# A change to a kernel

A Trainium2 kernel in raw Bass. Each change is traced through the code before it is run; then its result is given, and at the end why.

## The inputs

From the reference program:

~~~python
D_MODEL = 1024
BATCH = 1
SEQ = 1024
DEPTH = 1
GRID_W = 64
CTX_LEN = 256
EPS = 1e-6
ROPE_THETA = 10000.0
Q_BLOCK = 128
BRANCH_WIDTH = D_MODEL // 2
N_BRANCH = 3
DA_HEADS = 4
DA_V_DIM = BRANCH_WIDTH // DA_HEADS
DA_QK_DIM = DA_V_DIM // 2
POOL_WINDOWS = (2, 4, 8, 16)
POOL_GROUPS = 4
POOL_GROUP = BRANCH_WIDTH // POOL_GROUPS
WA_HEAD_DIM = 64
WA_HEADS = BRANCH_WIDTH // WA_HEAD_DIM
WA_KV_HEADS = 2
WA_GROUP = WA_HEADS // WA_KV_HEADS
WA_WINDOW = 128
WA_BLOCK = 128
D_FF = ((8 * D_MODEL + 3 * 256 - 1) // (3 * 256)) * 256
IN_SPLITS = (
    DA_HEADS * 2 * DA_QK_DIM,
    DA_HEADS * 2 * DA_QK_DIM,
    DA_HEADS * DA_V_DIM,
    BRANCH_WIDTH,
    WA_HEADS * WA_HEAD_DIM,
    WA_KV_HEADS * WA_HEAD_DIM,
    WA_KV_HEADS * WA_HEAD_DIM,
    N_BRANCH * D_MODEL,
)
kernel_name = 'hybrid_diffattn_pool_swa_adaln_block'
_drawn_inputs = setup_inputs
def setup_inputs(seed: int = 0) -> dict:
    key = jax.random.key(seed)
    ks = jax.random.split(key, 17)
    def nrm(k, shape, s):
        return jax.random.normal(k, shape, jnp.float32) * s
    return {
        'x': nrm(ks[0], (BATCH, SEQ, D_MODEL), 1.0),
        'c': nrm(ks[1], (BATCH, D_MODEL), 1.0),
        'ctx': nrm(ks[2], (BATCH, CTX_LEN, D_MODEL), 1.0),
        'c_ctx': nrm(ks[3], (D_MODEL,), 1.0),
        'w_ada': nrm(ks[4], (DEPTH, D_MODEL, 6 * D_MODEL), 0.5 * D_MODEL ** -0.5),
        'b_ada': nrm(ks[5], (DEPTH, 6 * D_MODEL), 0.02),
        'norm_g': 1.0 + nrm(ks[6], (DEPTH, 4, D_MODEL), 0.02),
        'w_in': nrm(ks[7], (DEPTH, D_MODEL, IN_WIDTH), D_MODEL ** -0.5),
        'da_lambda': nrm(ks[8], (DEPTH, 4, DA_QK_DIM), 0.1),
        'da_subln_g': 1.0 + nrm(ks[9], (DEPTH, DA_V_DIM), 0.02),
        'pool_w': nrm(ks[10], (DEPTH, POOL_GROUPS, POOL_GROUP, POOL_GROUP), POOL_GROUP ** -0.5),
        'pool_scale': 1.0 + nrm(ks[11], (DEPTH, BRANCH_WIDTH), 0.02),
        'wa_sink': nrm(ks[12], (DEPTH, WA_HEADS), 0.5),
        'w_branch': nrm(ks[13], (DEPTH, N_BRANCH, BRANCH_WIDTH, D_MODEL), BRANCH_WIDTH ** -0.5),
        'w_out': nrm(ks[14], (DEPTH, D_MODEL, D_MODEL), D_MODEL ** -0.5),
        'w_ffn_in': nrm(ks[15], (DEPTH, D_MODEL, 2 * D_FF), D_MODEL ** -0.5),
        'w_ffn_out': nrm(ks[16], (DEPTH, D_FF, D_MODEL), D_FF ** -0.5),
    }
def setup_inputs(seed=0):
    import zlib
    import numpy as np
    out = dict(_drawn_inputs(seed))
    spreads = {}
    factors = {'norm_g': 4.145, 'da_lambda': 5.024, 'da_subln_g': 8.0, 'pool_scale': 8.0, 'wa_sink': 8.0}
    for name, (base, spread) in spreads.items():
        noise = np.random.default_rng([zlib.crc32(name.encode()), seed]).standard_normal(out[name].shape)
        drawn = base * np.exp(spread * noise) if base else spread * noise
        out[name] = jnp.asarray(drawn.astype(out[name].dtype))
    for name, factor in factors.items():
        out[name] = (out[name] * factor).astype(out[name].dtype)
    return out
~~~

## The kernel

This version passes the check below. Parts that the changes do not touch are left out, as marked.

~~~python
import math
from contextlib import ExitStack
import numpy as np
import concourse.bass as bass
from concourse import mybir
F32 = mybir.dt.float32
F32R = mybir.dt.float32r
BF16 = mybir.dt.bfloat16
ALU = mybir.AluOpType
ACT = mybir.ActivationFunctionType
AX = mybir.AxisListType
P = 128
# ... lines 13 to 15 left out
TOK = SEQ + CTX
KC = D // P
TL = SEQ // P
TT = TOK // P
HALF = 512
NH = SEQ // HALF
GRID_W = 64
# ... lines 23 to 34 left out
FC = D_FF // P
# ... lines 36 to 40 left out
def parts_product(pe, out, stat, mov, first, last):
# ... lines 42 to 44 left out
    return pe.matmul(out, sl, mh, start=False, stop=last)
class Chain:
    def __init__(self, eng, sem, base=0):
        self.eng, self.sem, self.base, self.n = eng, sem, base, 0
    def did(self, ins):
        ins.then_inc(self.sem, 1)
        self.n += 1
    def settle(self):
        self.eng.wait_ge(self.sem, self.base + self.n)
    def link(self, ins):
        self.did(ins)
        self.settle()
def prepare(nc, sem, banks, io, keep):
# ... lines 58 to 60 left out
    UN = [(c, k) for c in range(3) for k in range(KC)]
    with ExitStack() as ctx:
        sb = lambda n, s, d=F32: ctx.enter_context(nc.sbuf_tensor(n, s, d))
        xt = sb("xt", [P, TT, D])
# ... lines 65 to 80 left out
        ss = sb("ss", [P, TT])
        rs = sb("rs", [P, TT])
# ... lines 83 to 87 left out
        turned, full_ready, hi_ready, dve = sem("pr_turned"), sem("pr_full"), sem("pr_hi"), sem("pr_dve")
# ... lines 89 to 113 left out
        def _(pe):
# ... lines 115 to 125 left out
            for u, (c, k) in enumerate(UN):
# ... lines 127 to 131 left out
                mm.then_inc(turned, 1)
        @block.scalar
        def _(act):
            act.wait_ge(small_in, 96)
            act.activation(econd[:], cond[:], ACT.Exp, scale=-1.0).then_inc(e_ready, 1)
            act.wait_ge(lam_dots, 1)
            act.activation(lamd[:, 2:4], lamd[:, 0:2], ACT.Exp).then_inc(lam_exp, 1)
            for t in range(TT):
# ... lines 140 to 148 left out
            for u, (c, k) in enumerate(UN):
                w = len(CH[c]) * P
                act.wait_ge(turned, u + 1)
# ... lines 152 to 154 left out
                act.activation(full[:, u % 4, 0:w], banks[u % 4][:, 0:w], ACT.Identity, scale=A[:, k, i:i + 1],
# ... lines 156 to 167 left out
        def _(v):
# ... lines 169 to 173 left out
            v.tensor_tensor(silu[:].rearrange("p k c -> p c k"), cond[:], econd[:], ALU.mult).then_inc(silu_ready, 1)
            ch.link(v.tensor_tensor(keep["silu_x"][:], cond[:, 0, :], econd[:, 0, :], ALU.mult))
            for i in range(2):
                ins = v.tensor_tensor_reduce(out=lamp[:, i, :], in0=lamv[:, 2 * i, :], in1=lamv[:, 2 * i + 1, :],
                                             scale=1.0, scalar=0.0, op0=ALU.mult, op1=ALU.add,
# ... lines 179 to 181 left out
            ch.did(v.scalar_tensor_tensor(out=neg_lam[:], in0=lamd[:, 3:4], scalar=-LAM_INIT, in1=lamd[:, 2:3],
                                          op0=ALU.add, op1=ALU.subtract))
            ch.link(v.tensor_scalar(sub_g[:], sub_g[:], 1.0 - LAM_INIT, None, ALU.mult))
            for c in range(3):
                a, b = CH[c][0], CH[c][-1] + 1
                v.wait_ge(sq_done, b)
                v.tensor_scalar(ss[:, a:b], ss[:, a:b], 1.0 / D, EPS, ALU.mult, ALU.add).then_inc(mean_ready, 1)
                v.wait_ge(rs_ready, c + 1)
                ch.link(v.reciprocal(rs[:, a:b], rs[:, a:b]))
                for t in CH[c]:
                    v.tensor_scalar(xt[:, t, :], xt[:, t, :], rs[:, t:t + 1], None, ALU.mult).then_inc(xn_ready, 1)
# ... lines 193 to 196 left out
            for i in range(2):
                ch.did(v.tensor_tensor(mod[:, :, i], banks[4][:, i:4 * KC:2], ada_b[:, 0:2 * KC], ALU.add))
            ch.settle()
            for i in range(2):
                v.scalar_tensor_tensor(out=A[:, :, i], in0=mod[:, KC:2 * KC, i], scalar=1.0, in1=norm_g[:, 0, :],
                                       op0=ALU.add, op1=ALU.mult).then_inc(ab_ready, 1)
# ... lines 203 to 208 left out
def project(nc, sem, banks, io, keep):
    h_hi, h_lo, ident = keep["h_hi"], keep["h_lo"], keep["ident"]
    with ExitStack() as ctx:
# ... lines 212 to 224 left out
        turned, st_ready, dve = sem("pj_turned"), sem("pj_st"), sem("pj_dve")
# ... lines 226 to 230 left out
        def tiles(kind):
            return TL if kind == "q" else TT
        LOOP_KINDS, LAST_KINDS = ("kv", "kv"), ("kv", "q")
        LAST = 2
        def item(it, j, t):
            return (it * 2 + j) * TT + t
        def uses(it, j, t):
            return (it * 2 + j) * (TT // 2) + t // 2
# ... lines 239 to 241 left out
        def _(sp):
            sp.dma_start(cosT[:], io["cosT"]).then_inc(table_in, 16)
            sp.dma_start(sinT[:], io["sinT"]).then_inc(table_in, 16)
            def turn(it, kinds, stacks, more):
                for j, kind in enumerate(kinds):
# ... lines 247 to 249 left out
                    for t in range(tiles(kind)):
                        col, units, has_v = content(kind, t)
# ... lines 252 to 267 left out
        def _(pe):
            def accumulate(it, j, t, kind):
                col, units, has_v = content(kind, t)
                bank = banks[(2 * j + t) % 4]
                pe.wait_ge(raw_ready, item(it, j, t) + 1)
                for k in range(KC):
                    if t == 0:
                        pe.wait_ge(w_lo_ready, it * 2 * KC + (j * KC + k + 1))
                    mm = parts_product(pe, bank[:, col:GW], (h_hi[:, k, t * P:(t + 1) * P], h_lo[:, k, t * P:(t + 1) * P]),
                                       (w_hi[j][:, k, col:GW], w_lo[j][:, k, col:GW]), k == 0, k == KC - 1)
                mm.then_inc(acc_done, 1)
            def turn_units(it, j, t, kind):
                col, units, has_v = content(kind, t)
# ... lines 281 to 285 left out
                mm.then_inc(turned, 1)
# ... lines 287 to 294 left out
            pe.sem_inc(turned, CR)
# ... lines 296 to 299 left out
        def _(act):
            def weight_hi(group, slot, k, landed):
                act.wait_ge(w_in[slot], landed)
                act.activation(w_hi[slot][:, k, :], w_raw[slot][:, k, :], ACT.Copy).then_inc(w_hi_ready, 1)
            def copy_units(it, j, t, kind):
                col, units, has_v = content(kind, t)
                act.wait_ge(turned, item(it, j, t) + 1 + CR)
# ... lines 307 to 309 left out
                ins = act.activation(st[t % 2][:, 0:n, :], banks[b][:, 0:n * P].rearrange("p (u n) -> p u n", n=P), ACT.Copy)
                if units > 4:
                    ins = act.activation(st[t % 2][:, 4:units, :],
                                         banks[b + 1][:, 0:(units - 4) * P].rearrange("p (u n) -> p u n", n=P), ACT.Copy)
                ins.then_inc(st_ready, 1)
            def turn(it, kinds, more):
                todo = [(j, t, kind) for j, kind in enumerate(kinds) for t in range(tiles(kind))]
                for i, (j, t, kind) in enumerate(todo):
                    col, units, has_v = content(kind, t)
# ... lines 319 to 321 left out
                    act.activation(raw[t % 2][:, col:GW], banks[(2 * j + t) % 4][:, col:GW], ACT.Copy).then_inc(raw_ready, 1)
# ... lines 323 to 328 left out
            act.sem_inc(raw_ready, 4)
            act.sem_inc(st_ready, CR)
            for s in range(2):
                act.sem_inc(st_out[s], 16)
                act.sem_inc(v_out[s], 16)
# ... lines 334 to 351 left out
        def _(v):
            def cut_tile(ch, it, j, t, kind):
                col, units, has_v = content(kind, t)
                src, c = raw[t % 2], cut[t % 2]
                v.wait_ge(raw_ready, item(it, j, t) + 1 + 4)
                v.wait_ge(turned, item(it, j, t) + 1)
                x = src[:, col:col + units * HD].rearrange("p (u d) -> p u d", d=HD)
                if t < TL:
# ... lines 360 to 362 left out
                    ch.did(v.tensor_tensor(rot[:, 0:units, :], x, cs, ALU.mult))
                    ch.did(v.tensor_tensor(swp[:, 0:units, 0:HD:2], x[:, :, 1:HD:2], sn[:, :, 0:HD:2], ALU.mult))
                    ch.link(v.tensor_tensor(swp[:, 0:units, 1:HD:2], x[:, :, 0:HD:2], sn[:, :, 1:HD:2], ALU.mult))
                    x = rot[:, 0:units, :]
                    ch.link(v.tensor_tensor(x, x, swp[:, 0:units, :], ALU.add))
                ch.did(v.tensor_copy(c[:, 0:units, 0, :], x))
                ch.settle()
                v.tensor_tensor(c[:, 0:units, 1, :], x, c[:, 0:units, 0, :].bitcast(F32), ALU.subtract)\
                 .then_inc(cut_ready, 1)
            OWN = 2 * (5 * TL + (TT - TL))
            v.sem_inc(cut_ready, CR)
            weight_lo(v, 0, 0)
            v.wait_ge(table_in, 32)
            def turn(it, kinds):
                ch = Chain(v, dve, it * OWN)
# ... lines 378 to 381 left out
            with v.Fori(0, LAST) as it:
                assert turn(it, LOOP_KINDS) == OWN
            turn(LAST, LAST_KINDS)
def wide_product(pe, outs, stat, movs, first, last):
# ... lines 386 to 389 left out
    for out, (mh, ml) in zip(outs, movs):
        mm = pe.matmul(out, sl, mh, start=False, stop=last)
    return mm
def features(nc, sem, banks, io, keep):
    h_hi, h_lo, psum = keep["h_hi"], keep["h_lo"], keep["psum"]
    silu_x, A2, B2, gate_row = keep["silu_x"], keep["A2"], keep["B2"], keep["gate_row"]
    G = len(POOL_WINDOWS)
    TILES = G + 3 * KC
# ... lines 398 to 402 left out
    with ExitStack() as ctx:
# ... lines 404 to 487 left out
        def _(pe):
# ... lines 489 to 506 left out
            pe.sem_inc(acc_done, 2)
# ... lines 508 to 531 left out
        def _(act):
            def weight_hi(f, slot, landed):
                act.wait_ge(w_in[slot], landed)
                act.wait_ge(acc_done, f + 1)
                act.activation(w_hi[slot][:], w_raw[slot][:], ACT.Copy).then_inc(w_hi_ready, 1)
            def gate(f, slot):
# ... lines 538 to 543 left out
                act.sem_inc(taken, 1)
            act.sem_inc(taken, 2)
            for n in range(NH):
                act.sem_inc(gst_out[n], 16)
# ... lines 548 to 550 left out
            act.activation(pw_hi[:], pw[:], ACT.Copy).then_inc(pw_ready, 1)
            act.wait_ge(upad_clear, 1)
            for g in range(G):
# ... lines 554 to 556 left out
                act.activation(upad[:, PAD:PAD + SEQ], psum[:, 2 * HALF * (g % 2):2 * HALF * (g % 2 + 1)],
                               ACT.Copy).then_inc(u_ready, 1)
                act.wait_ge(u_ready, g + 1)
                act.sem_inc(taken, 1)
# ... lines 561 to 574 left out
        def _(pool):
            pool.wait_ge(w_lo_ready, 2)
            with pool.Fori(1, TILES // 2) as it:
# ... lines 578 to 580 left out
        def _(v):
# ... lines 582 to 584 left out
            ch.did(v.memset(upad[:, 0:PAD], 0.0))
            ch.did(v.memset(upad[:, PAD + SEQ:], 0.0))
            ch.link(v.memset(ones[:], 1.0))
            v.sem_inc(upad_clear, 1)
            v.sem_inc(piece_used, 2)
            v.wait_ge(pw_ready, 1)
            v.tensor_tensor(pw_lo[:], pw[:], pw_hi[:].bitcast(F32), ALU.subtract).then_inc(pw_ready, 1)
            def branch(g):
# ... lines 593 to 595 left out
                v.tensor_scalar(yb[:], psum[:, 4 * HALF:6 * HALF], pscale[:, g:g + 1], None, ALU.mult).then_inc(yb_ready, 1)
            for g, w in enumerate(POOL_WINDOWS):
# ... lines 598 to 605 left out
                ch.link(v.tensor_tensor(other[:, 0:SEQ], src[:, PAD - w // 2:PAD - w // 2 + SEQ], inv, ALU.mult))
                ch.link(v.tensor_tensor(other[:, 0:SEQ], other[:, 0:SEQ], upad[:, PAD:PAD + SEQ], ALU.subtract))
                v.sem_inc(u_used, 1)
# ... lines 609 to 615 left out
            with v.Fori(0, A_TURNS) as it:
                own = Chain(v, dve, it * (4 * (KC - 1)) + n0)
                for q in range(4):
                    out = acc[:].rearrange("p (a n) -> p a n", n=AC)[:, it * 4 + q, :]
                    v.wait_ge(piece_in[q % 2], it * 32 + 16 * (q // 2) + 16)
                    own.link(v.tensor_scalar(out, piece[q % 2][:, 0, :], silu_x[:, 0:1], None, ALU.mult))
                    for k in range(1, KC):
                        ins = v.scalar_tensor_tensor(out=out, in0=piece[q % 2][:, k, :], scalar=silu_x[:, k:k + 1], in1=out,
                                                     op0=ALU.mult, op1=ALU.add)
# ... lines 625 to 629 left out
            v.sem_inc(ada_ready, 1)
# ... lines 631 to 633 left out
            v.sem_inc(row_used, 1)
            fin.did(v.tensor_copy(B2[:], m2[:, 0:KC]))
            fin.did(v.scalar_tensor_tensor(out=A2[:], in0=m2[:, KC:2 * KC], scalar=1.0, in1=ngT[:, 2, :], op0=ALU.add,
                                           op1=ALU.mult))
            for i in range(2):
# ... lines 639 to 642 left out
                v.tensor_tensor(out, out, grow, ALU.mult).then_inc(row_used, 1)
# ... lines 644 to 664 left out
def diff(nc, sem, banks, io, keep):
    psum, ident, neg_lam, o, ss = keep["psum"], keep["ident"], keep["neg_lam"], keep["o"], keep["o_ss"]
    TILES = 2 * TL
    LAG_TURN, LAG_AV = 2, 3
    COLS = [(0, HALF), (HALF, HALF), (2 * HALF, TOK - 2 * HALF)]
    with ExitStack() as ctx:
        sb = lambda n, s, d=F32: ctx.enter_context(nc.sbuf_tensor(n, s, d))
        heads = [keep["head0"], (sb("q_st1", [P, 2, SEQ], F32R), sb("k_st1", [P, 2, TOK], F32R), sb("k_sw1", [P, 2, TOK], F32R),
                                 sb("val1", [P, TT, P]))]
# ... lines 674 to 676 left out
        at = [sb(f"at{b}", [P, TT, P]) for b in range(2)]
# ... lines 678 to 681 left out
        rec = sb("rec", [P, 4, 2])
# ... lines 683 to 685 left out
        a_ready, av_done, o_ready, sq_done, dve = sem("da_a"), sem("da_av"), sem("da_o"), sem("da_sq"), sem("da_dve")
        turned, free = ([sem(f"da_{n}{b}") for b in range(2)] for n in ("turned", "free"))
        RING = ("last", "low", "high")
        KEYS = {"low": range(0, 4), "high": range(4, 8), "last": range(8, TT)}
        STEPS = TILES + LAG_AV
        USES = (3 * TILES + 2) // 2
        def slot(it, i, what):
            n = 3 * (i - LAG_TURN) + RING.index(what)
            return n % 2, it * USES + n // 2
        block = ctx.enter_context(nc.Block())
        @block.sync
        def _(sp):
            load_head(io, sp, 1, heads[1], head_in[1])
            for j in range(2):
                sp.wait_ge(av_done, TL * (j + 1))
                load_head(io, sp, 2 + j, heads[j], head_in[j])
            sp.wait_ge(av_done, TL * 3)
            load_window_qk(io, sp, 0, window_buffers(keep), keep["qk_in"])
        @block.tensor
        def _(pe):
            def use(it, i, what):
                b, used = slot(it, i, what)
                pe.wait_ge(free[b], used + 1)
                return b, banks[6 + b]
            def scores(it, i):
                j, t = i // TL, i % TL
                if t == 0:
                    pe.wait_ge(head_in[j], 80 * it + 80)
                for s in range(2):
                    pe.wait_ge(exp_done[s], it * TILES + i + 1)
                    q = q_st[j][:, s, t * P:(t + 1) * P]
                    for c, (c0, w) in enumerate(COLS):
                        out = banks[3 * s + c][:, 0:w]
                        pe.matmul(out, q, k_st[j][:, s, c0:c0 + w], start=True, stop=False)
                        mm = pe.matmul(out, q, k_sw[j][:, s, c0:c0 + w], start=False, stop=True)
                    mm.then_inc(sc_done[s], 1)
            def turn(it, t, i, what):
                b, bank = use(it, i, what)
                for n, k in enumerate(KEYS[what]):
                    mm = pe.transpose(bank[:, n * P:(n + 1) * P], a[t % 2][:, k * P:(k + 1) * P], ident[:])
                return b, mm
            def products(t, bank):
                for k in range(TT):
                    mm = pe.matmul(bank[:, 2 * P:3 * P], at[t % 2][:, k, :], val[t // TL][:, k, :], start=(k == 0), stop=(k == TT - 1))
                return mm
            with pe.Fori(0, 2) as it:
                for i in range(STEPS):
                    t = i - LAG_TURN
                    if i < TILES:
                        scores(it, i)
                    if t >= 0:
                        if t < TILES:
                            pe.wait_ge(a_ready, it * TILES + t + 3)
                            b, mm = turn(it, t, i, "last")
                        else:
                            b, bank = use(it, i, "last")
                        if t >= 1:
                            for what in ("low", "high"):
                                bb, used = slot(it, i - 1, what)
                                pe.wait_ge(free[bb], used + 2)
                            mm = products(t - 1, banks[6 + b])
                            mm.then_inc(av_done, 1)
                            pe.wait_ge(av_done, it * TILES + t)
                            pe.sem_inc(turned[b], 1)
                        else:
                            mm.then_inc(turned[b], 1)
                    if 0 <= t < TILES:
                        for what in ("low", "high"):
                            b, mm = turn(it, t, i, what)
                            mm.then_inc(turned[b], 1)
                pe.sem_inc(turned[slot(it, STEPS - 1, "low")[0]], 1)
        @block.scalar
        def _(act):
            def exp(it, i, s):
                N = it * TILES + i
                act.wait_ge(neg_ready[s], N + 1)
                act.wait_ge(sc_done[s], N + 1)
                act.wait_ge(a_ready, N + 1)
                act.activation(e[i % 2][s][:], psum[:, 3 * s * HALF:3 * s * HALF + TOK], ACT.Exp, scale=SCALE,
                               bias=neg_m[:, i % 2, s:s + 1], accum_out=sums[:, i % 2, s:s + 1]).then_inc(exp_done[s], 1)
            def copy_out(it, i, what):
                b, used = slot(it, i, what)
                act.wait_ge(turned[b], used + 1)
# ... lines 769 to 774 stand in the diff
                act.wait_ge(sq_done, it * TILES + t + 1)
                act.activation(junk[:], o[:, bass.ds(col, 1), :].rearrange("p a n -> p (a n)"), ACT.Square,
                               accum_out=ss[:, bass.ds(col, 1)]).then_inc(sq_done, 1)
            act.sem_inc(sq_done, 1)
            for s in range(2):
                act.sem_inc(exp_done[s], 1)
            with act.Fori(0, 2) as it:
# ... lines 782 to 787 stand in the diff
                        copy_out(it, i, "high")
                    if i >= LAG_AV:
                        square(it, i - LAG_AV)
        @block.vector
        def _(v):
            def maximum(ch, it, i, s):
                v.wait_ge(sc_done[s], it * TILES + i + 1)
                ch.link(v.tensor_reduce(mx[:, s:s + 1], psum[:, 3 * s * HALF:3 * s * HALF + TOK], AX.X, ALU.max))
                v.tensor_scalar(neg_m[:, i % 2, s:s + 1], mx[:, s:s + 1], -SCALE, None, ALU.mult).then_inc(neg_ready[s], 1)
            def reciprocals(ch, it, i):
                for s in range(2):
                    v.wait_ge(exp_done[s], it * TILES + i + 2)
                ch.link(v.reciprocal(rec[:, i % 4, :], sums[:, i % 2, :]))
                ch.link(v.tensor_scalar(c1[:, i % 2:i % 2 + 1], rec[:, i % 4, 1:2], sums[:, i % 2, 0:1], neg_lam[:, 0:1],
                                        ALU.mult, ALU.mult))
            def combine(it, t):
                if t >= 2:
                    b, used = slot(it, t - 2 + LAG_TURN, "high")
# ... lines 806 to 836 stand in the diff
                        reciprocals(ch, it, i)
                v.sem_inc(free[slot(it, STEPS - 1, "low")[0]], 1)
                assert ch.n == OWN
def window(nc, sem, banks, io, keep):
    psum, ident, y_hi, y_lo = keep["psum"], keep["ident"], keep["y_hi"], keep["y_lo"]
    o_da, ss, sub_g = keep["o"], keep["o_ss"], keep["sub_g"]
    UN = 2 * TL
    BAND = 3 * P
    KEYS = CTX + BAND
    GROUPS = DA_HEADS * TL // 4
    with ExitStack() as ctx:
        sb = lambda n, s, d=F32: ctx.enter_context(nc.sbuf_tensor(n, s, d))
        q_st, k_st, k_sw = window_buffers(keep)
        val = sb("wval", [P, TT, HD])
        e = [[sb(f"we{b}{s}", [P, KEYS]) for s in range(2)] for b in range(2)]
        pt = [sb(f"wpt{b}", [P, 2, KEYS // P, P]) for b in range(2)]
        o = [sb(f"wo{b}", [P, 2, HD]) for b in range(2)]
        ident_r, mask_r = sb("ident_r", [P, P], F32R), sb("mask_r", [P, BAND], F32R)
        mask = sb("mask", [P, BAND])
        sink, nsink = sb("sink", [P, WA_HEADS]), sb("nsink", [P, WA_HEADS])
        mx, neg_m, sums, es, rec = (sb("wmx", [P, 2]), sb("wneg_m", [P, 2, 2]), sb("wsums", [P, 2, 2]), sb("wes", [P, 2, 2]),
                                    sb("wrec", [P, 4, 2]))
        y_in = [sb(f"y_in{j}", [P, SEQ]) for j in range(2)]
        const_in, qk_in, v_in, y_landed = sem("wa_const_in"), keep["qk_in"], sem("wa_v_in"), [sem(f"wa_y_in{j}") for j in range(2)]
        const_ready, yb_hi_ready, yb_lo_ready = sem("wa_const"), sem("wa_yb_hi"), sem("wa_yb_lo")
        ss_ready, root_ready, da_ready, da_turned, ya_hi_ready, ya_lo_ready = (
            sem(f"wa_{n}") for n in ("ss", "root", "da", "da_turned", "ya_hi", "ya_lo"))
        sc_done, neg_ready, exp_done = ([sem(f"wa_{n}{s}") for s in range(2)] for n in ("sc", "neg", "exp"))
        es_in_ready, es_ready, o_ready, yc_hi_ready, dve = (sem(f"wa_{n}") for n in ("es_in", "es", "o", "yc_hi", "dve"))
        turned, free = ([sem(f"wa_{n}{b}") for b in range(4)] for n in ("turned", "free"))
        def tiles_of(u):
            blk = u // 2
            return [0, 1] + [2 + b for b in range(max(blk - 1, 0), min(blk + 2, TL))]
        def squares(u):
            todo = [(s, k) for s in range(2) for k in range(len(tiles_of(u)))]
            return [todo[n:n + 4] for n in range(0, len(todo), 4)]
        STEPS = UN + 3
        ring = {}
        for i in range(STEPS):
            if 0 <= i - 2 < UN:
                ring["av", i - 2, 0] = len(ring)
            if 0 <= i - 1 < UN:
                for part in range(len(squares(i - 1))):
                    ring["turn", i - 1, part] = len(ring)
            if 0 <= i - 3 < UN:
                ring["out", i - 3, 0] = len(ring)
        assert len(ring) % 4 == 0
        PER_BANK = len(ring) // 4
        def slot(kv, what, u, part=0):
            n = ring[what, u, part]
            return n % 4, kv * PER_BANK + n // 4
        block = ctx.enter_context(nc.Block())
        @block.sync
        def _(sp):
            def load_v(kv):
                v = io["vals"][DA_HEADS].rearrange("t p (g d) -> g p t d", g=WA_KV)[kv]
                sp.dma_start(val[:, 2:TT, :], v[:, 0:TL, :]).then_inc(v_in, 16)
                sp.dma_start(val[:, 0:2, :], v[:, TL:TT, :]).then_inc(v_in, 16)
            sp.dma_start(mask[:], io["mask"]).then_inc(const_in, 16)
            sp.dma_start(sink[:], io["wa_sink"].to_broadcast([P, WA_HEADS])).then_inc(const_in, 16)
            load_v(0)
            for j in range(2):
                sp.dma_start(keep["b_raw"][j][:], io["w_br"][j]).then_inc(keep["b_in"][j], 16)
            for n in range(BC):
                if n >= 2:
                    sp.wait_ge(yb_lo_ready, n - 1)
                sp.dma_start(y_in[n % 2][:], io["yb"][n]).then_inc(y_landed[n % 2], 16)
            for s in range(2):
                sp.wait_ge(sc_done[s], UN)
            load_window_qk(io, sp, 1, (q_st, k_st, k_sw), qk_in)
            b, used = slot(0, "av", UN - 1)
            sp.wait_ge(turned[b], used + 1)
            load_v(1)
        QK_DMAS, V_DMAS = 16 * (8 + WA_GROUP), 16 * 2
        @block.tensor
        def _(pe):
            def use(kv, what, u, part=0):
                b, used = slot(kv, what, u, part)
                pe.wait_ge(free[b], used + 1)
                return b, banks[4 + b]
            def scores(kv, u):
                blk, pair = u // 2, u % 2
                if u == 0:
                    pe.wait_ge(qk_in, QK_DMAS * kv + QK_DMAS)
                band = tiles_of(u)[2]
                width = (len(tiles_of(u)) - 2) * P
                for s in range(2):
# ... lines 924 to 927 left out
                    out, at = banks[2 * s + 1][:, 0:width], slice(band * P, band * P + width)
                    pe.matmul(out, q, k_st[:, at], start=True, stop=False)
                    pe.matmul(out, q, k_sw[:, at], start=False, stop=False)
# ... lines 931 to 933 left out
            def turn(kv, u):
                for s in range(2):
                    pe.wait_ge(exp_done[s], kv * UN + u + 2)
                for part, todo in enumerate(squares(u)):
# ... lines 938 to 940 left out
                    mm.then_inc(turned[b], 1)
            def products(kv, u):
                if u == 0:
                    pe.wait_ge(v_in, V_DMAS * kv + V_DMAS)
                for part in range(len(squares(u))):
                    b, used = slot(kv, "turn", u, part)
                    pe.wait_ge(free[b], used + 2)
# ... lines 948 to 953 left out
                mm.then_inc(turned[b], 1)
            def out(kv, u):
                pe.wait_ge(o_ready, kv * UN + u + 1)
                b, bank = use(kv, "out", u)
                pe.transpose(bank[:, 0:P], o[u % 2][:].rearrange("p s d -> p (s d)"), ident[:]).then_inc(turned[b], 1)
# ... lines 959 to 967 left out
            with pe.Fori(0, WA_KV) as kv:
                for i in range(STEPS):
# ... lines 970 to 978 left out
        def _(act):
            def exp(kv, u, s):
# ... lines 981 to 984 left out
                if u >= 2:
                    b, used = slot(kv, "turn", u - 2, len(squares(u - 2)) - 1)
                    act.wait_ge(turned[b], used + 1)
                act.activation(e[u % 2][s][:, 0:keys], psum[:, 2 * s * HALF + CTX:2 * s * HALF + CTX + keys], ACT.Exp, scale=SCALE,
# ... lines 989 to 992 left out
            def copy_out(kv, u):
                b, used = slot(kv, "turn", u, 0)
                act.wait_ge(turned[b], used + 1)
                act.activation(pt[u % 2][:, 0, 0:4, :], banks[4 + b].rearrange("p (k n) -> p k n", n=P), ACT.Copy)\
                   .then_inc(free[b], 1)
            def output_hi(kv, u):
                b, used = slot(kv, "out", u)
                act.wait_ge(turned[b], used + 1)
                dst = y_hi[2][:, bass.ds(kv * 2 + u % 2, 1), u // 2 * P:(u // 2 + 1) * P].rearrange("p a q -> p (a q)")
                act.activation(dst, banks[4 + b][:, 0:P], ACT.Copy).then_inc(yc_hi_ready, 1)
# ... lines 1003 to 1005 left out
            act.activation(mask_r[:], mask[:], ACT.Copy).then_inc(const_ready, 1)
            act.activation(ident_r[:], ident[:], ACT.Copy).then_inc(const_ready, 1)
            for s in range(2):
                act.sem_inc(exp_done[s], 1)
            for g in range(GROUPS):
                act.wait_ge(da_turned, g + 1)
                act.activation(y_hi[0][:, g // NH, g % NH * HALF:(g % NH + 1) * HALF], banks[g % 4], ACT.Copy,
                               scale=sub_g[:, 0:1]).then_inc(ya_hi_ready, 1)
            for n in range(BC):
                act.wait_ge(y_landed[n % 2], 16 * (n // 2 + 1))
                act.activation(y_hi[1][:, n, :], y_in[n % 2][:], ACT.Copy).then_inc(yb_hi_ready, 1)
            with act.Fori(0, WA_KV) as kv:
                for i in range(STEPS):
# ... lines 1019 to 1021 left out
                    if 0 <= i - 1 < UN:
                        copy_out(kv, i - 1)
# ... lines 1024 to 1034 left out
        def _(v):
            def maximum(ch, kv, u, s):
# ... lines 1037 to 1039 left out
                v.tensor_scalar(neg_m[:, u % 2, s:s + 1], mx[:, s:s + 1], -SCALE,
                                nsink[:, bass.ds(kv * WA_GROUP + 2 * (u % 2) + s, 1)], ALU.mult, ALU.min)\
                 .then_inc(neg_ready[s], 1)
            def sinks(kv, u):
                for s in range(2):
                    v.wait_ge(neg_ready[s], kv * UN + u + 1)
                v.tensor_tensor(es[:, u % 2, :], neg_m[:, u % 2, :], sink[:, bass.ds(kv * WA_GROUP + 2 * (u % 2), 2)], ALU.add)\
                 .then_inc(es_in_ready, 1)
            def reciprocals(ch, kv, u):
# ... lines 1049 to 1052 left out
                ch.link(v.reciprocal(rec[:, u % 4, :], sums[:, u % 2, :]))
            def output(kv, u):
                b, used = slot(kv, "av", u)
                v.wait_ge(turned[b], used + 1)
                v.tensor_tensor(o[u % 2][:], banks[4 + b][:, 0:P].rearrange("p (s d) -> p s d", s=2),
                                rec[:, u % 4, :].unsqueeze(2).to_broadcast([P, 2, HD]), ALU.mult).then_inc(o_ready, 1)
                v.wait_ge(o_ready, kv * UN + u + 1)
                v.sem_inc(free[b], 1)
            def copy_out(kv, u, part):
                b, used = slot(kv, "turn", u, part)
                v.wait_ge(turned[b], used + 1)
                for n0, s, k0, cnt in split_runs(squares(u)[part]):
                    ins = v.tensor_copy(pt[u % 2][:, s, k0:k0 + cnt, :],
                                        banks[4 + b][:, n0 * P:(n0 + cnt) * P].rearrange("p (k n) -> p k n", n=P))
                ins.then_inc(free[b], 1)
            def output_lo(kv, u):
                b, used = slot(kv, "out", u)
                v.wait_ge(yc_hi_ready, kv * UN + u + 1)
                at = (slice(None), bass.ds(kv * 2 + u % 2, 1), slice(u // 2 * P, (u // 2 + 1) * P))
                v.tensor_tensor(y_lo[2][at].rearrange("p a q -> p (a q)"), banks[4 + b][:, 0:P],
                                y_hi[2][at].rearrange("p a q -> p (a q)").bitcast(F32), ALU.subtract).then_inc(free[b], 1)
            def normalise(g):
                out = o_da[:, 4 * g:4 * g + 4, :]
                v.tensor_tensor(out, out, ss[:, 4 * g:4 * g + 4].unsqueeze(2).to_broadcast([P, 4, P]), ALU.mult)\
                 .then_inc(da_ready, 1)
            ch = Chain(v, dve)
            v.tensor_scalar(ss[:], ss[:], 1.0 / DA_V, EPS, ALU.mult, ALU.add).then_inc(ss_ready, 1)
# ... lines 1080 to 1083 left out
            for g in range(GROUPS):
                v.wait_ge(ya_hi_ready, g + 1)
                at = (slice(None), g // NH, slice(g % NH * HALF, (g % NH + 1) * HALF))
                v.scalar_tensor_tensor(out=y_lo[0][at], in0=banks[g % 4], scalar=sub_g[:, 0:1], in1=y_hi[0][at].bitcast(F32),
                                       op0=ALU.mult, op1=ALU.subtract).then_inc(ya_lo_ready, 1)
# ... lines 1089 to 1091 left out
            ch.link(v.tensor_scalar(nsink[:], sink[:], -1.0, None, ALU.mult))
            for b in range(4):
                v.sem_inc(free[b], 1)
            OWN = 4 * UN
            with v.Fori(0, WA_KV) as kv:
                ch = Chain(v, dve, kv * OWN + 2)
                for i in range(STEPS):
# ... lines 1099 to 1104 left out
                    if 0 <= i - 1 < UN:
                        for part in range(1, len(squares(i - 1))):
                            copy_out(kv, i - 1, part)
# ... lines 1108 to 1111 left out
                assert ch.n == OWN
# ... lines 1113 to 1120 left out
def merge(nc, sem, banks, io, keep):
# ... lines 1122 to 1124 left out
    with ExitStack() as ctx:
# ... lines 1126 to 1166 left out
        def _(act):
            with act.Fori(0, TURNS) as it:
                for j in range(2):
                    act.wait_ge(w_in[j], it * 16 + 16)
                    act.wait_ge(acc_done, (it * 2 + j) * 3 + 1)
                    act.activation(w_hi[j][:], w_raw[j][:], ACT.Copy).then_inc(w_hi_ready, 1)
# ... lines 1173 to 1182 left out
        def _(v):
            v.sem_inc(taken, 4)
            v.sem_inc(acc_done, 7)
            for j in range(2):
                weight_lo(v, j, j)
            OWN = 4
            with v.Fori(0, TURNS // 2) as it:
                ch = Chain(v, dve, it * OWN)
                for q in range(4):
# ... lines 1192 to 1194 left out
                    for i in range(3):
                        r = (3 * q + i) % 4
                        v.wait_ge(acc_done, t * 3 + i + 8)
                        ins = v.tensor_tensor(out if i == 0 else tmp[:], psum[:, 2 * r * HALF:2 * (r + 1) * HALF],
                                              g[q % 2][:, i, :], ALU.mult)
# ... lines 1200 to 1206 left out
                assert ch.n == OWN
def residual(nc, sem, banks, io, keep):
    psum, ident, m, h_hi, h_lo = keep["psum"], keep["ident"], keep["m"], keep["h2_hi"], keep["h2_lo"]
    A2, B2, row = keep["A2"], keep["B2"], keep["gate_row"]
    with ExitStack() as ctx:
# ... lines 1212 to 1222 left out
        x_ready, xn_ready, turned, full_ready, h_ready, dve = (sem(f"rs_{n}") for n in ("x", "xn", "turned", "full", "h", "dve"))
# ... lines 1224 to 1245 left out
        def _(pe):
            def turn(t):
# ... lines 1248 to 1253 left out
                mm.then_inc(turned, 1)
# ... lines 1255 to 1270 left out
        def _(act):
            def cut_m(t):
                if t >= 2:
                    act.wait_ge(acc_done, t - 1)
                act.activation(m_hi[t % 2][:], m[:, :, t * P:(t + 1) * P], ACT.Copy).then_inc(m_hi_ready, 1)
            cut_m(0)
            for k in range(KC):
                act.wait_ge(w_in[k % 2], 16 * (k // 2 + 1))
                act.activation(w_hi[:, k, :], w_raw[k % 2][:], ACT.Copy).then_inc(w_hi_ready, 1)
            cut_m(1)
            for t in range(TL):
# ... lines 1282 to 1295 left out
                act.wait_ge(turned, t + 1)
                if t:
                    act.wait_ge(h_ready, t)
                for k in range(KC):
                    act.activation(full[:, k, :], banks[4 + 2 * (t % 2) + k // 4][:, (k % 4) * P:(k % 4 + 1) * P],
                                   ACT.Identity, scale=A2[:, k:k + 1], bias=B2[:, k:k + 1]).then_inc(full_ready, 1)
# ... lines 1302 to 1311 left out
        def _(v):
# ... lines 1313 to 1318 left out
            for t in range(TL):
# ... lines 1320 to 1322 left out
                v.tensor_scalar(ss[:, t % 2, 0:1], ss[:, t % 2, 0:1], 1.0 / D, EPS, ALU.mult, ALU.add).then_inc(mean_ready, 1)
                v.wait_ge(root_ready, 2 * t + 1)
                ch.link(v.reciprocal(root(0), root(0)))
                if t:
                    v.wait_ge(turned, t)
                ch.link(v.scalar_tensor_tensor(out=xn[:], in0=acc, scalar=root(0), in1=row[:], op0=ALU.mult, op1=ALU.mult))
                v.sem_inc(taken, 1)
# ... lines 1330 to 1332 left out
                v.tensor_scalar(ss[:, t % 2, 1:2], ss[:, t % 2, 1:2], 1.0 / D, EPS, ALU.mult, ALU.add).then_inc(mean_ready, 1)
# ... lines 1334 to 1336 left out
                v.tensor_scalar(xn[:], x[t % 2][:], root(1), None, ALU.mult).then_inc(xn_ready, 1)
                v.wait_ge(full_ready, KC * (t + 1))
                at = (slice(None), slice(None), slice(t * P, (t + 1) * P))
                ch.link(v.tensor_copy(h_hi[at], full[:]))
                v.tensor_tensor(h_lo[at], full[:], h_hi[at].bitcast(F32), ALU.subtract).then_inc(h_ready, 1)
def ffn_in(nc, sem, banks, io, keep):
# ... lines 1343 to 1345 left out
    with ExitStack() as ctx:
# ... lines 1347 to 1378 left out
        def _(act):
            def weight_hi(b, slot, landed):
                act.wait_ge(w_in[slot], landed)
                act.wait_ge(acc_done, b + 1)
                act.activation(w_hi[slot][:], w_raw[slot], ACT.Copy).then_inc(w_hi_ready, 1)
# ... lines 1384 to 1409 left out
        def _(v):
            v.sem_inc(f_ready, 4)
            v.sem_inc(acc_done, 2)
            for j in range(2):
                weight_lo(v, j, j)
            with v.Fori(0, TURNS) as it:
                for b in range(1, DEPTH, 2):
                    v.wait_ge(acc_done, it * DEPTH + b + 3)
                    for n in range(NH):
                        v.wait_ge(silu_ready, it * DEPTH + b + n)
                        v.tensor_tensor(f[:, it * 2 + b // 2, n * HALF:(n + 1) * HALF], banks[2 * b + n], act_g[n][:],
                                        ALU.mult).then_inc(f_ready, 1)
def ffn_out(nc, sem, banks, io, keep):
# ... lines 1423 to 1425 left out
    STEPS = NH * FC
    HEAD = (2, 3)
    LOOP = (FC - 4 - HEAD[0]) // BUFS, (FC - 4 - HEAD[1]) // BUFS
    with ExitStack() as ctx:
# ... lines 1430 to 1491 left out
        def _(pe):
# ... lines 1493 to 1499 left out
            def step(c, k, q):
# ... lines 1501 to 1505 left out
                if q == FC - 2:
# ... lines 1507 to 1512 left out
                    pe.sem_inc(acc_k, 2)
# ... lines 1514 to 1521 left out
        def _(act):
            def cut(c, k, q):
# ... lines 1524 to 1527 left out
                act.activation(w_hi[j][:], w_raw[S % 2][:], ACT.Copy).then_inc(w_hi_ready, 1)
                act.activation(f_hi[j][:], f[:, k, c * HALF:(c + 1) * HALF], ACT.Copy).then_inc(f_hi_ready, 1)
# ... lines 1530 to 1539 left out
            act.sem_inc(acc_k, BUFS)
# ... lines 1541 to 1556 left out
        def _(v):
# ... lines 1558 to 1563 left out
            def scale(c):
                v.wait_ge(row_in, 16)
                for t in range(T):
# ... lines 1567 to 1569 left out
                    v.tensor_scalar(one, one, 1.0 / D, EPS, ALU.mult, ALU.add).then_inc(mean_ready, 1)
# ... lines 1571 to 1574 left out
                    v.scalar_tensor_tensor(out=y[t][:], in0=psum[:, 2 * t * HALF:2 * (t + 1) * HALF], scalar=one, in1=row[:],
                                           op0=ALU.mult, op1=ALU.mult).then_inc(y_ready, 1)
            halves(v, cut, scale)
def tables():
# ... lines 1579 to 1581 left out
    col = np.tile(np.arange(GRID_W, dtype=f), rows)
    n_freq = HD // 4
    inv = (f(ROPE_THETA) ** (-np.arange(n_freq, dtype=f) / f(n_freq))).astype(f)
    ang = np.concatenate([row[:, None] * inv, col[:, None] * inv], axis=-1).astype(f)
# ... lines 1586 to 1621 left out
SCRATCH = {"stacks_da": [DA_HEADS, 4, P, TOK], "stacks_wa": [10, P, TOK], "vals": [DA_HEADS + 1, TT, P, P],
           "gates": [3, KC, P, SEQ], "yb": [BC, P, SEQ], "x_mid": [TL, P, D], "late_row": [1, D]}
def program(nc, io, upto=99):
    with ExitStack() as ctx:
# ... lines 1626 to 1632 left out
        banks = [psum[:, i * HALF:(i + 1) * HALF] for i in range(8)]
# ... lines 1634 to 1637 left out
        with ExitStack() as first:
# ... lines 1639 to 1649 left out
            keep["head0"] = [tensor(attention, n, shape, d, "right") for n, shape, d in
                             (("q_st0", [P, 2, SEQ], F32R), ("k_st0", [P, 2, TOK], F32R), ("k_sw0", [P, 2, TOK], F32R),
                              ("val0", [P, TT, P], F32))]
# ... lines 1653 to 1702 left out
~~~

## The check

Each version is built for the chip and then run in the instruction-level simulator with its race detector on. The run must end, and the outputs must be finite and agree with the reference within bounds. A version can fail by a data race, a semaphore race, a deadlock, NaN or inf, wrong values, a read of memory that it has not written, or a refusal by the build. The simulator fills memory that was never written with NaN and refuses most reads of bytes that still belong to an earlier tile.

## Change 1, to the kernel above

~~~diff
--- before.py
+++ after.py
@@ -769,6 +769,19 @@
                 tiles, t = KEYS[what], i - LAG_TURN
                 act.activation(at[t % 2][:, tiles[0]:tiles[-1] + 1, :],
                                banks[6 + b].rearrange("p (k n) -> p k n", n=P), ACT.Copy).then_inc(free[b], 1)
+            def copy_last(it, i):
+                b, used = slot(it, i, "last")
+                t = i - LAG_TURN
+                act.wait_ge(turned[b], used + 1)
+                if t >= 1:
+                    act.activation(o[:, bass.ds(it * TILES + (t - 1), 1), :].rearrange("p a n -> p (a n)"),
+                                   banks[6 + b][:, 2 * P:3 * P], ACT.Copy, scale=rec[:, (t - 1) % 4, 0:1]).then_inc(o_ready, 1)
+                if t < TILES:
+                    act.activation(at[t % 2][:, 8:TT, :], banks[6 + b][:, 0:2 * P].rearrange("p (k n) -> p k n", n=P), ACT.Copy)\
+                       .then_inc(free[b], 1)
+                else:
+                    act.wait_ge(o_ready, it * TILES + t)
+                    act.sem_inc(free[b], 1)
             def square(it, t):
                 col = it * TILES + t
                 act.wait_ge(o_ready, it * TILES + t + 1)
@@ -782,6 +795,9 @@
                 for i in range(STEPS):
                     if i < TILES:
                         exp(it, i, 0)
+                    if i >= LAG_TURN:
+                        copy_last(it, i)
+                    if i < TILES:
                         exp(it, i, 1)
                     if LAG_TURN <= i < TILES + LAG_TURN:
                         copy_out(it, i, "low")
@@ -806,31 +822,16 @@
                     v.wait_ge(turned[b], used + 1)
                 v.scalar_tensor_tensor(out=a[t % 2][:], in0=e[t % 2][1][:], scalar=c1[:, t % 2:t % 2 + 1],
                                        in1=e[t % 2][0][:], op0=ALU.mult, op1=ALU.add).then_inc(a_ready, 1)
-            def copy_out(ch, it, i):
-                b, used = slot(it, i, "last")
-                t = i - LAG_TURN
-                v.wait_ge(turned[b], used + 1)
-                if t < TILES:
-                    ch.did(v.tensor_copy(at[t % 2][:, 8:TT, :], banks[6 + b][:, 0:2 * P].rearrange("p (k n) -> p k n", n=P)))
-                if t >= 1:
-                    col = it * TILES + (t - 1)
-                    out = o[:, bass.ds(col, 1), :].rearrange("p a n -> p (a n)")
-                    v.tensor_scalar(out, banks[6 + b][:, 2 * P:3 * P], rec[:, (t - 1) % 4, 0:1], None, ALU.mult).then_inc(o_ready, 1)
-                    v.wait_ge(o_ready, it * TILES + t)
-                ch.settle()
-                v.sem_inc(free[b], 1)
             for b in range(2):
                 v.sem_inc(free[b], 1)
             v.sem_inc(a_ready, 2)
-            OWN = 5 * TILES
+            OWN = 4 * TILES
             with v.Fori(0, 2) as it:
                 ch = Chain(v, dve, it * OWN)
                 for i in range(STEPS):
                     if i < TILES:
                         maximum(ch, it, i, 0)
                         maximum(ch, it, i, 1)
-                    if i >= LAG_TURN:
-                        copy_out(ch, it, i)
                     if 1 <= i < TILES + 1:
                         combine(it, i - 1)
                     if i < TILES:
~~~

### Trace

1. Hunks in order. (a) New ACT function `copy_last`: reads banks 6/7, writes `o` and `at[..., 8:TT]`, reads `rec`, waits `turned[b]`, increments `o_ready` and `free[b]`. (b) The ACT loop calls it between `exp(it, i, 0)` and `exp(it, i, 1)`. (c) The Vector `copy_out` is removed with its waits on `turned[b]`, on `o_ready` and its `settle`. (d) `OWN` goes from `5 * TILES` to `4 * TILES`. (e) The Vector call is removed from the step loop. The line `v.sem_inc(free[slot(it, STEPS - 1, "low")[0]], 1)` after that loop stays.

2. Numbers. TL = 8, TILES = 16, STEPS = 19 (i = 0..18), USES = 50 // 2 = 25. The ring index is n = 3(i - 2) + {last 0, low 1, high 2}, bank number b = n % 2, used = 25·it + n // 2.

3. `OWN`. Per tile the Vector chain has two `maximum` links and two `reciprocals` links, so 4·16 = 64. The removed `ch.did` accounted for the fifth. `assert ch.n == OWN` holds and the base `it * OWN` agrees.

4. Operands of `copy_last`. ScalarE may read PSUM and write SBUF in fp32; the scale is a `[P, 1]` SBUF operand. The source `0:2P` seen as (k n) gives k = 2, which matches `8:TT` with TT = 10. The operands are legal.

5. Is `rec` written before ACT reads it? At step i, ACT reads `rec[(t-1) % 4]`, with t = i - 2. Vector links `reciprocals` for tile t-1, then issues `combine(t-1)`, which raises `a_ready`. PE waits `it * TILES + t + 3` (when t = 16 its wait for `it * TILES + 18` at step 17 serves), then raises `turned[b]`, on which ACT waits. For i = 3, tile 0 is covered by PE's wait on a_ready 4. The read is ordered.

6. Is `rec` overwritten too early? Vector writes `rec[i % 4]` at step i; its old tile i-4 is read by ACT at step i-1. `reciprocals(i)` waits `exp_done[s] >= it*16 + i + 2`, that is exp(i) done. The exps of step i follow `copy_last(i-1)` on ACT, whose queue is strict FIFO. For i = 4, tile 0 was read at step 3, before exp(4). This closes.

7. `at[t % 2][:, 8:TT]`: its old reader is `products(t-2)`, issued by PE at step i-1. ACT's wait on `turned[b]` for last(i) comes from PE after that product; matmuls complete in order. The new reader, `products(t)` at step i+1, waits for high(i) to be freed. high(i) has the same bank as last(i) and could be used only after last(i) was freed. This closes in the middle of a turn.

8. Could ACT now deadlock, having `copy_last(i)` in front of `exp(i, 1)`? PE at step i needs exp(i-1) for its scores, combine(i-2) for `turn`, and free low/high(i-1). ACT issued all of the exps and frees among these in step i-1 or earlier, and combine(i-2) needs only exp(i-2) and earlier turns. `square(it, i-3)` waits for o_ready of tile t-1, which `copy_last(i)` has issued. The last trip, i = 18, has t = 16: the `else` branch waits o_ready 16·it + 16, which its own activation supplies. No cycle is found.

9. `free[b]` inside `copy_last`: the `o` activation reads the bank first, and the later `at` copy carries the increment. FIFO order on ACT covers the earlier read. At t = 0 only the copy runs, with one increment. At t = 16, `sem_inc` follows the `o_ready` wait. There is one increment per use, as before.

10. Waits that went with the removed block. At i = 18 Vector used to wait `turned[0]` for last(18) (n = 48, used 24). PE gives that only after its waits for low(17) (n = 46, bank 0) and high(17) (n = 47, b = 1, used 23, so `free[1] >= 25`). Hence the final increment of `free[1]` (slot low(18), n = 49, b = 1) came after every real release and every PE wait of that turn. What holds it back now?

11. Vector's tail after the change: step 15 does the maxima, combine(14) and reciprocals(15); step 16 does only `combine(it, 15)`, which waits for high(15), n = 41, b = 1, used 20: `turned[1] >= 21` in turn 0. Steps 17 and 18 contain nothing. The next instruction is `v.sem_inc(free[1], 1)`. No wait for steps 16, 17 or 18 remains before it.

12. By hand in turn 0, bank 1. Uses are n = 1, 3, ..., 41 high(15), 43 low(16), 45 last(17), 47 high(17). `free[1]` starts at 1. PE at low(16) waits `free[1] >= 22`: 21 releases through n = 41. PE at last(17) waits `free[1] >= 23`, meant to be the release of n = 43 by ACT. If ACT has released only through n = 41, the count is 22; Vector's early increment makes it 23. The wait is met without ACT's release of low(16).

13. Is there a hidden order from `a_ready`? At step 17 PE waits `a_ready >= 18`, which is combine(15). That makes Vector's tail reachable just then; it does not tie ACT's `copy_out(16, "low")` to anything. Vector may even increment before PE's wait for 22, since combine(15) only needs high(15) turned, not released; then value 22 could come with n = 41 still unread. Two engines now feed one semaphore whose waits either increment can satisfy.

14. Consequence in memory: PE transposes last(17) into bank 7 columns 0:2P while ACT may still read low(16) from bank 7, which is also a bank conflict. The `free[1] >= 25` wait before `products(15)` at step 18 can likewise pass with high(17) unreleased. These accesses come after the wrongly met wait.

15. Forecast. Operands, counts, `rec`, `at` and progress all hold. The fault is the remaining Vector increment of `free[1]`, which lost the waits that put it at the end of the turn. It is unordered with ACT's releases and PE's waits on every schedule, whereas the bank overlap depends on timing and follows the wait. A semaphore race is expected as the first report, with a data race on bank 7 as the second candidate.

Verdict before the run: it fails with a semaphore race (chance of passing: 5 in 100).

### Result

The version failed with a semaphore race.

~~~text
SemaphoreRace: PE (I-5440) waits for semaphore $185 da_free1 >= 22, which can be met by Activation (I-5990) (incremented it to 22) and also by DVE (I-6525) (incremented it to 23): on hardware the wait may pass after either.
~~~

## Trying a fix

Step 13 found it: the wait `da_free1 >= 22` is PE's at low(16), counting ACT's release of high(15) to 22; the increment shown to 23 is Vector's closing one. The repair can issue that filler after last(18) is turned, and ACT's `copy_last` already waits for this.

~~~diff
--- before.py
+++ after.py
@@ -805,4 +805,5 @@
                     if i >= LAG_AV:
                         square(it, i - LAG_AV)
+                act.sem_inc(free[slot(it, STEPS - 1, "low")[0]], 1)
         @block.vector
         def _(v):
@@ -837,5 +838,4 @@
                     if i < TILES:
                         reciprocals(ch, it, i)
-                v.sem_inc(free[slot(it, STEPS - 1, "low")[0]], 1)
                 assert ch.n == OWN
 def window(nc, sem, banks, io, keep):
~~~

PE turns last(18) only after waiting `free[1] >= 25`, and ACT waits for that turn before the moved increment to 26, which the next turn's low(2) needs. The total stays one initial, 24 releases and one filler. Vector's first maximum of turn 1 still waits for PE to finish turn 0. The remaining risk is a hidden race in the other waits that Vector lost; the printed orders for `rec`, `at` and `a` appear closed. Chance of passing: 91 in 100.

The patched version passed the check.

The pass confirms that the moved increment removes the reported race and that nothing behind it stops the check; the patched version was not run on a chip. The patch cures the fault: the increment again follows every counted release of its turn. It gives up no part of the change and adds no wait, since `copy_last` at i = 18 already stands before it on ACT. Both lines were tested only together.

The try named PE's wait at low(16), but the message does not single it out. At step 16 PE waits for `free[1] >= 22` twice: first before `products(13)`, where `used + 2` for high(15) is 22, and again at low(16). Both waits count ACT's release of high(15), and the moved increment comes after both. At step 18 PE also transposes nothing: it marks last(18) turned after `products(15)`.

## Why change 1 failed

An increment that a wait did not count, but that can meet it in place of one it counted, must be ordered after that wait, or after the increments it counted; Vector's was neither. Before the change, `v.wait_ge(turned[b], used + 1)` at i = 18 supplied that order. A chip would be harmed too: PE may write bank 7 while ACT reads it, or `products(13)` may read its part of `at` before ACT has written it from high(15). The Trainium skill's PSUM page says that such a collision raises an error and mostly gives wrong data (not run).

The trace in hindsight. Right, and by the real cause. Steps 10 to 13 decided it: the removed `turned` wait, Vector's empty steps 17 and 18, and the count of `free[1]`. Step 13 even placed DVE's increment near PE's wait for 22, where the message reports it.

Step 14's overlap on bank 7 was never reported, because the run stopped at the wait. The patched version does not have it, since ACT's increment comes last. Its pass also supports the closures of `rec`, `at`, `OWN` and progress in the simulator.

To carry over. When a block moves to another engine, look at any increment left behind on the old engine and find which wait of the moved block kept it last. Then ask, for each wait on that semaphore that does not count it, whether it is still ordered after the wait or after the increments that the wait counts.
